# A change to a kernel

A Trainium2 kernel in raw Bass. Each change is traced through the code before it is run; then its result is given, and at the end why.

## The inputs

From the reference program:

~~~python
D_MODEL = 1024
BATCH = 1
SEQ = 256
DEPTH = 2
D_MIX = D_MODEL
HG_HEADS = 4
HG_DK = 64
HG_DV = 64
HG_QK = HG_HEADS * HG_DK
HG_W = HG_HEADS * HG_DV
GD_HEADS = 4
GD_DK = 128
GD_DV = 128
GD_QK = GD_HEADS * GD_DK
GD_W = GD_HEADS * GD_DV
RG_W = D_MIX - HG_W - GD_W
RG_BLOCKS = 4
RG_BD = RG_W // RG_BLOCKS
RG_C = 8.0
CONV_W = 4
D_FF = 2816
CHUNK = 64
EPS = 1e-6
SPLIT_SIZES = (HG_QK, HG_QK, HG_W, HG_W, GD_QK, GD_QK, GD_W, GD_W, GD_HEADS, GD_HEADS, RG_W, RG_W)
SPLIT_POINTS = tuple(int(p) for p in np.cumsum(SPLIT_SIZES)[:-1])
N_IN = int(sum(SPLIT_SIZES))
DEPTH_2 = 1
PLE_DIM = 256
RET_HEADS = 4
RET_QK_DIM = 256
RET_V_DIM = 512
RET_CHUNK = 128
RET_ROPE_BASE = 10000.0
DIL_GROUPS = ((128, 1), (512, 4), (2048, 16))
DIL_SLOTS = 8
DIL_HEAD_DIM = 64
DIL_BLOCK = 128
ROPE_THETA = 500000.0
ROPE_DIM = DIL_HEAD_DIM // 4
D_FF_2 = 4 * D_MODEL
RET_QK_W = RET_HEADS * RET_QK_DIM
RET_V_W = RET_HEADS * RET_V_DIM
DIL_HEADS = len(DIL_GROUPS) * DIL_SLOTS
def setup_inputs(seed=0):
    out = dict(first_inputs(seed))
    for name, value in second_inputs(seed + 1).items():
        if name != "x":
            out[name + "_2"] = value
    return out
def setup_inputs(seed=0):
    import zlib
    import numpy as np
    out = dict(_drawn_inputs(seed))
    spreads = {}
    factors = {'hg_norm_w': 4.696,
     'gd_norm_w': 3.373,
     'rg_br': 6.645,
     'rg_bi': 4.56,
     'norm_ffn2': 3.65,
     'b_gate_2': 8.0,
     'g_post_mix_2': 4.082,
     'g_pre_mlp_2': 12.963,
     'g_post_mlp_2': 19.656,
     'g_pre_ple_2': 33.549,
     'b_ple_gate_2': 64.0,
     'g_post_ple_2': 25.806}
    for name, (base, spread) in spreads.items():
        noise = np.random.default_rng([zlib.crc32(name.encode()), seed]).standard_normal(out[name].shape)
        drawn = base * np.exp(spread * noise) if base else spread * noise
        out[name] = jnp.asarray(drawn.astype(out[name].dtype))
    for name, factor in factors.items():
        out[name] = (out[name] * factor).astype(out[name].dtype)
    return out
~~~

## The kernel

This version passes the check below. Parts that the changes do not touch are left out, as marked.

~~~python
from contextlib import ExitStack
import numpy as np
import concourse.bass as bass
from concourse import mybir
ALU = mybir.AluOpType
ACT = mybir.ActivationFunctionType
AX = mybir.AxisListType
F32 = mybir.dt.float32
F32R = mybir.dt.float32r
I32 = mybir.dt.int32
P = 128
T = 256
NT = T // P
# ... lines 14 to 17 left out
PC = 256
PANEL = KD * PC
# ... lines 20 to 26 left out
RET_H, RET_QK, RET_V = 4, 256, 512
# ... lines 28 to 92 left out
def build(nc, ap, out, stop_at=None):
    ctx = ExitStack()
    with ctx:
# ... lines 96 to 98 left out
        def sem(name):
            if name not in sems:
                sems[name] = ctx.enter_context(nc.semaphore(name))
            return sems[name]
# ... lines 103 to 125 left out
        acc = ctx.enter_context(nc.psum_tensor("acc", [P, KD * T], F32))
        colb4 = ctx.enter_context(nc.psum_tensor("colb", [P, 4, 2 * T], F32))
        colb, aux = colb4[:, 0:3, :], colb4[:, 3, :]
        bank = [acc[:, 512 * i:512 * i + 512] for i in range(4)]
# ... lines 130 to 197 left out
        rv = view(4096, NT, RET_H * RET_V)
# ... lines 199 to 210 left out
        dtok = arena[:, 9216:9216 + 8 * PC].rearrange("p (s j n) -> p s j n", s=2, j=NT)
# ... lines 212 to 241 left out
        acc_reader = [None]
        def panel(src, kt, ncols, kind, xop, ready, **more):
            nonlocal n_col, n_act, n_dve, n_row
            r = dict(p=len(panels), src=src, kt=kt, nc=ncols, kind=kind, xop=xop, ready=ready, **more)
            if kind != "row" and early[0]:
                n_scaled[0] += 1
                r.update(xop=g_op(early[1]["ops"]), ready=[], gained=count["fill"] if early[0] == EARLY else None, scaled=n_scaled[0],
# ... lines 249 to 268 left out
        def wide(w, c0, ready, dst, between=None, fn=ACT.Copy):
            nonlocal n_col, n_act
            for half in range(2):
                if half and between:
                    between()
                get = (lambda kk, half=half: u_op(4 * half + kk))
                r = dict(p=len(panels), src=w[:, 4 * half:4 * half + 4, c0:c0 + 2 * PC], kt=KD // 2, nc=2 * PC, kind="W",
                         xop=get, ready=ready, half=half, c=n_col, by="act", dst=dst, fn=fn)
                panels.append(r)
                schedule.append(("panel", r))
            for m in range(NT):
                n_act += 1
                bank_users.append(("act", n_act))
                n_col += 1
            r["n"] = n_act
            return r
        def resident(w, xop, ready, dst):
            nonlocal n_col, n_act
            r = dict(p=len(panels), src=kpn(w), kt=2, nc=D, kind="P", xop=xop, ready=ready, c=n_col, by="act", dst=dst,
# ... lines 288 to 296 left out
        def step(name, **more):
            schedule.append((name, dict(panel=len(panels), nx=count["x"], op=len(ops), **more)))
# ... lines 299 to 318 left out
        def x_update(kind, **more):
            count["x"] += 1
            step("x_update", kind=kind, group=count["group"], first=0, **more)
            if kind in ("half", "whole"):
                acc_reader[0] = ("x_updated", 4 * count["x"])
            if kind == "post":
                count["normed"] += 1
                acc_reader[0] = ("acc_normed", 4 * count["normed"])
        def operand(src, ready):
            r = dict(r=len(ops), src=src, ready=ready)
# ... lines 329 to 337 left out
        def row_gemm_panel(w, i, r, first, last, base=None, woven=False, by_token=False):
            if r is not None:
                ready = [("op_ready", r["r"] + 1)]
                r["panel"] = len(panels)
                get = op_tiles(r)
            else:
                ready = base[0]
                get = (lambda kk, i=i: base[1](2 * i + kk))
            if first and acc_reader[0]:
                ready = ready + [acc_reader[0]]
            p = panel(kpn(w)[:, 2 * i:2 * i + 2, :], 2, D, "row", get, ready, first=first, last=last, woven=woven, by_token=by_token)
# ... lines 349 to 355 left out
        def two_banks(r, c0, pair):
            a = 0 if (c0 % 3 == 0) == (pair == 0) else 2
            r.update(both=n_both[0], banks=slice(a, a + 2),
                     free=[n for n in range(c0 - 3, c0) if n % 3 in (a, a + 1)] if r["c"] - c0 < 2 else None)
            n_both[0] += 1
            last_both[r["c"]] = n_both[0]
        def ffn(layer, gain, gate, up, down):
            f = pre_norm(gain, KD * layer)
            n = D_FF // PC
            todo = None
            first_both = None
            for i in range(n):
                g = panel(kpn(gate)[:, :, i * PC:(i + 1) * PC], KD, PC, "A", u_op, [("u_ready", 4 * f)],
# ... lines 369 to 379 left out
                u = panel(kpn(up)[:, :, i * PC:(i + 1) * PC], KD, PC, "A", u_op, [], by="dve",
# ... lines 381 to 395 left out
        def mixer(l):
            f = pre_norm("norm_mix", KD * l)
            w = kpn(ap["w_in"][l])
            ready = [("u_ready", 4 * f)]
            def cp(c0, n, kind, evac, by="act", **more):
                return panel(w[:, :, c0:c0 + n], KD, n, kind, u_op, ready, by=by, evac=evac, **more)["n"]
            def y_operand(i, ready):
                r = operand(u32[:, 2 * i:2 * i + 2, :].rearrange("p a b -> p (a b)"), [ready])
# ... lines 404 to 406 left out
            def gd_panel(i, **more):
                return cp(1024 + i * PC, PC, "A",
                          ("tap", gd_in[:, 2 * i:2 * i + 2, 3:], qkv[:, 2 * i:2 * i + 2, :], 48 * l + 36 + 2 * i), **more)
            b = cp(RGX0, PC, "A", ("copy", rg_in[:, :, 3:], 0))
            e = gd_panel(0)
            step("rg_conv", l=l, evac=b)
            def held(c0, dst):
                return panel(w[:, :, c0:c0 + PC], KD, PC, "A", u_op, ready, by="act", evac=("silu", dst), evac_later=True)
            f = cp(256, PC, "A", ("sigmoid", hf), split_first=True)
# ... lines 416 to 447 left out
            for n in range(4):
                step("hg_exponents", l=l, n=n)
            step("hg_q", l=l, evac=q["n"])
            d = cp(RGX0 + PC, PC, "A", ("gelu", rgate))
            step("rg_sweep", l=l)
            step("hg_powers", l=l, n=0)
            step("gd_x0", l=l)
            e = cp(512, PC, "B", ("copy", hv, 0), next_later=True)
            for n in (1, 2, 3):
                step("hg_powers", l=l, n=n)
            step("hg_first", l=l)
            step("rg_end", l=l, evac=d)
            n = 0
            for i in range(1, 7):
                step("gd_y", l=l, i=i)
                for half in range(2):
                    if n < 9 and (half == 0 or i <= 3):
                        step("hg_level", l=l, n=n, evac=e)
                        n += 1
                    if half == 0:
                        step("gd_z", l=l, i=i)
                    if n <= 9 and (half == 0 or i <= 3) and n + 3 < 8:
                        step("hg_exponents", l=l, n=n + 3)
                if i == 1:
                    y_rg = operand(u32[:, 6:8, :].rearrange("p a b -> p (a b)"), [("rg_y", l + 1)])
                    step("op_hi", r=y_rg)
                if i == 4:
                    step("op_lo", r=y_rg)
            acc_reader[0] = ("gd_solved", 2 * l + 2)
            woven = row_gemm_panel(ap["w_out"][l], 3, y_rg, True, False, woven=True)
            step("hg_out", l=l, woven=woven)
            step("gd_chunks", l=l)
            y_hg = y_operand(0, ("hg_y", l + 1))
            step("gd_norm", l=l)
            row_gemm_panel(ap["w_out"][l], 0, y_hg, False, False)
            tail_c[l] = n_col
            ready = [("gd_orstd", 2 * l + 1)]
            step("gd_out", l=l, i=0)
            y_gd = y_operand(1, ("gd_out", 2 * l + 1))
            e = cp(2560 + PC, PC, "A", ("silu", z[:, 2:4, :]))
            step("gd_out", l=l, i=1, evac=e)
            row_gemm_panel(ap["w_out"][l], 1, y_gd, False, False)
            y_gd = y_operand(2, ("gd_out", 2 * l + 2))
            row_gemm_panel(ap["w_out"][l], 2, y_gd, False, True)
            x_update("whole")
        for l in range(DEPTH):
            ffn(l, "norm_ffn1", ap["ffn1_gate"][l], ap["ffn1_up"][l], ap["ffn1_down"][l])
            if stop_at == "ffn1":
                break
            mixer(l)
            if stop_at == "mix":
                break
            ffn(l, "norm_ffn2", ap["ffn2_gate"][l], ap["ffn2_up"][l], ap["ffn2_down"][l])
            if stop_at == "layer":
                break
        def second_block():
            f = pre_norm("final_mix_2", 0, root="final_root")
            count["x"] += 1
            w = kpn(ap["w_in_2"][0])
            ready = [("u_ready", 4 * f)]
            def cp(c0, kind, evac):
                return panel(w[:, :, c0:c0 + PC], KD, PC, kind, u_op, ready, by="act", evac=evac)["n"]
            step("ret_tables", f=f)
            step("load_p")
            for i in range(8):
                e = cp(i * PC, "A", ("copy", rqk[:, 2 * i:2 * i + 2, :], 0))
                if i == 1:
                    step("final_squares")
                if i == 3:
                    step("final_strips")
                if i == 4:
                    step("final_total")
                if i == 5:
                    step("final_x")
                if i == 6:
                    step("ret_sines")
            step("rope", evac=e)
            step("dil_tables")
            for i in range(4):
                g = wide(w, 4096 + 2 * i * PC, ready, rg[:, :, 2 * i * PC:2 * (i + 1) * PC], fn=ACT.Silu)["n"]
# ... lines 528 to 535 stand in the diff
                for i in range(2):
                    r = operand(rt_banks[h][i], [("ret_turned", 2 * h + i + 1)])
# ... lines 538 to 556 stand in the diff
            ret_turn(2)
            step("ret_values", h=3, evac=e)
            ret_rows(1, 0)
            ret_rows(1, 1)
            ret_turn(3)
            step("dil_sines")
            for h in (2, 3):
                for i in range(2):
                    ret_rows(h, i)
            step("ya")
            acc_reader[0] = ("ya_ready", 1)
            base = 6144
            for i in range(6):
                r = wide(w, base + 2 * i * PC, ready, dtok[:, i % 2, :, :])
                r["tok"] = i
                step("dil_rope", i=i, evac=r["n"])
                if i:
                    step("dil_turn", i=2 * i - 2)
                    step("dil_turn", i=2 * i - 1)
            for i in range(3):
                if i == 2:
                    step("dil_first", units=(0, 1))
                e = wide(w, base + 3072 + 2 * i * PC, ready, av[:, :, 2 * i * PC:2 * (i + 1) * PC],
                         (lambda: step("dil_first", units=(2, 3))) if i == 2 else None)["n"]
                if i == 0:
                    step("dil_turn", i=10)
                    step("dil_turn", i=11)
            step("dil", evac=e)
            for i in range(4):
                r = panel(w[:, :, 10752 + i * PC:10752 + (i + 1) * PC], KD, PC, "A", u_op, [], by="act",
                          evac=("gate_bias", act_t[:, i % 2, :], "b_gate_2", 2 * i, i), in_dil=i == 0)
                step("gate_ya", i=i, evac=r["n"])
                if i == 1:
                    step("dil_end")
                if i == 2:
                    rs = [operand(u32[:, 2 * j:2 * j + 2, :].rearrange("p a b -> p (a b)"), [("dil_ot", j + 1)]) for j in range(2)]
                    for o in rs:
                        step("op_hi", r=o)
                        step("op_lo", r=o)
            for i in range(2):
                row_gemm_panel(ap["w_dil_out_2"][0], i, rs[i], i == 0, i == 1)
            step("yb")
            acc_reader[0] = ("yb_ready", 4)
            rs_dil = len(ops)
            rs = []
            for i in range(4):
                e = cp(11776 + i * PC, "A", ("gate_bias", sga[:, 2 * i:2 * i + 2, :], "b_gate_2", KD + 2 * i, None))
                step("mixed", i=i, evac=e, dil_op=rs_dil)
                r = operand(u32[:, 2 * i:2 * i + 2, :].rearrange("p a b -> p (a b)"), [("mixed_ready", i + 1)])
                step("op_hi", r=r)
                step("op_lo", r=r)
                rs.append(r)
            for i in range(4):
                if i == 3:
                    p_op = operand(p32[:, :, :].rearrange("p a b -> p (a b)"), [("p_loaded", 16)])
                    step("op_hi", r=p_op)
                    step("op_lo", r=p_op)
                row_gemm_panel(ap["w_o_2"][0], i, rs[i], i == 0, i == 3)
            n = norm_sum("acc")
            p_op["panel"] = len(panels)
            resident(ap["w_ple_in_2"][0], op_tiles(p_op), [("op_ready", p_op["r"] + 1)], ple_e)
            x_update("post", norm=n, gain="g_post_mix_2")
            if stop_at == "mix2":
                return
            f = pre_norm("g_pre_mlp_2", 0)
            todo = []
            for i in range(16):
                panel(kpn(ap["w_up_2"][0])[:, :, i * PC:(i + 1) * PC], KD, PC, "A", u_op,
                      [("u_ready", 4 * f)], by="act", evac=("relu", len(ops)))
                step("relu2", r=len(ops), evac=n_act)
                if i >= 3:
                    if i == 15:
                        step("acc_turn", n=count["turn"])
                    row_gemm_panel(ap["w_down_2"][0], i - 3, todo.pop(0), i == 3, False, by_token=i < 15)
                    if i == 14:
                        acc_out()
                r = operand(hid[:, len(ops) % 2, :], [("hid_ready", i + 1)] + [("panel_used", len(panels) + 1)] * (i == 0))
                todo.append(r)
                for o in todo if i == 1 else [r] if i else []:
                    step("op_hi", r=o)
# ... lines 637 to 644 left out
            for i in range(4):
                e = panel(kpn(ap["w_ple_gate_2"][0])[:, :, i * PC:(i + 1) * PC], KD, PC, "A", u_op,
# ... lines 647 to 682 left out
        def chunk_of(v, b):
            return v[:, 2 * PC * b:2 * PC * b + 2 * PC]
# ... lines 685 to 860 left out
        def _(pe):
            def mm(o, a, b, start=True, stop=True):
                return pe.matmul(o, a, b, start=start, stop=stop, skip_group_check=True)
            def row_part(r, part):
                wh = split_view(w_hi, r).rearrange("p (k n) -> p k n", k=r["kt"])
                wl = split_view(w_lo, r).rearrange("p (k n) -> p k n", k=r["kt"])
                op_ready = dict(r["ready"]).get("op_ready")
                if part == 1:
                    pe.wait_ge(sem("w_lo_ready"), r["p"] + 1)
                if part == 2 and op_ready:
                    pe.wait_ge(sem("op_ready"), op_ready)
                for kk in range(r["kt"]):
                    xh, xl = r["xop"](kk)
                    for i in range(4 if r["by_token"] else 0):
                        last = mm(bank[i], (xh, xh, xl)[part][:, P * (i // 2):P * (i // 2) + P],
                                  (wh, wl, wh)[part][:, kk, 2 * T * (i % 2):2 * T * (i % 2) + 2 * T],
                                  r["first"] and part == 0 and kk == 0, False)
                    for m in range(0 if r["by_token"] else KD):
                        last = mm(acc[:, T * m:T * m + T], (wh, wl, wh)[part][:, kk, P * m:P * m + P], (xh, xh, xl)[part],
                                  r["first"] and part == 0 and kk == 0 and m % 2 == 0, False)
                return last
            def col_part(r, part, b, stop=False):
                w = split_view((w_hi, w_hi, w_lo)[part], r).rearrange("p (k n) -> p k n", k=r["kt"])
                u_ready = dict(r["ready"]).get("u_ready")
                if r["p"] < 2:
                    if part != 1:
                        first_ready(pe, ("hi", "", "lo")[part], r["p"], b)
                elif part == 2 and b == 0:
                    pe.wait_ge(sem("w_lo_ready"), r["p"] + 1)
                if part == 1 and b == 1 and r.get("half") == 1 and r["p"] > 1:
                    parts_sum(r)
                if r.get("gained") and part == 1:
                    pe.wait_ge(sem("gained"), 4 * (r["gained"] - 1) + b + 1)
                if u_ready and part < 2:
                    pe.wait_ge(sem(("u_hi_ready", "u_ready")[part]), u_ready - 3 + b)
                for kk in (2 * b, 2 * b + 1):
                    if r.get("gained") and part == 0:
                        if kk == 0 and r.get("first_half"):
                            pe.wait_ge(sem("g_first"), r["first_half"])
                        elif kk == 1 or kk % 2 == 0:
                            pe.wait_ge(sem("g_hi_ready"), 4 * (r["gained"] - 1) + b + 1)
                    xh, xl = r["xop"](kk)
                    xo = (xh, xl, xh)[part]
                    for m in range(max(r["nc"] // P, 1)):
                        o, m_ = col_bank(r)[:, T * m:T * m + T], slice(P * m, P * m + P)
                        pair = (w[:, kk, m_], xo) if r["kind"] == "A" else (xo[:, m_], w[:, kk, :])
                        last = mm(o, *pair, part == 0 and kk == 0 and m == 0, stop and kk == 2 * b + 1)
                return last
            def two_bank_panel(r):
                if r["free"]:
                    for n in r["free"]:
                        evacuated(pe, n)
                else:
                    pe.wait_ge(sem("both_added"), r["both"] - 1)
                for name, v in r["ready"]:
                    pe.wait_ge(sem(name), v)
                o = colb4[:, r["banks"], :]
                wh, wl = (split_view(w, r).rearrange("p (k n) -> p k n", k=KD) for w in (w_hi, w_lo))
                pe.wait_ge(sem("w_hi_ready"), r["p"] + 1)
                for kk in range(KD):
                    for m in range(2):
                        mm(o[:, m, :].rearrange("p (a t) -> p a t", t=T), wh[:, kk, P * m:P * m + P], u_both[:, :, kk, :], kk == 0, False)
                pe.wait_ge(sem("w_lo_ready"), r["p"] + 1)
                for kk in range(KD):
                    for m in range(2):
                        last = mm(o[:, m, 0:T], wl[:, kk, P * m:P * m + P], u_hi[:, kk, :], False, kk == KD - 1)
                last.then_inc(sem("panel_used"), 1)
            def strips(o, n, b):
                pe.wait_ge(sem("sq_ready"), 4 * (n - 1) + b + 1)
                for kk in (2 * b, 2 * b + 1):
                    g = slice(32 * (kk % 4), 32 * (kk % 4) + 32)
                    last = mm(o[g, :], ones[:, 0:32], sq[:, kk, :], kk < 4, kk >= 2)
                return last
            def first_strips(b):
                pe.wait_ge(sem("sq_ready"), b + 1)
                for kk in (2 * b, 2 * b + 1):
                    g = slice(32 * (kk % 4), 32 * (kk % 4) + 32)
                    last = mm(aux[g, 0:T], ones[:, 0:32], sq[:, kk, :], kk < 4, kk >= 4)
                return last
            def gemm(r):
                p = r["p"]
                if r.get("in_dil"):
                    return
                if "both" in r:
                    two_bank_panel(r)
                    return
# ... lines 947 to 953 stand in the diff
                    col_bank_free(pe, r["c"] - 3)
                if p >= 2:
                    pe.wait_ge(sem("w_hi_ready"), p + 1)
                wh = split_view(w_hi, r).rearrange("p (k n) -> p k n", k=r["kt"])
                wl = split_view(w_lo, r).rearrange("p (k n) -> p k n", k=r["kt"])
                if r["kind"] == "row" and r["last"]:
                    pe.wait_ge(sem("w_lo_ready"), p + 1)
                    if op_ready:
                        pe.wait_ge(sem("op_ready"), op_ready)
                    for b in range(4):
                        for kk in range(r["kt"]):
                            xh, xl = r["xop"](kk)
                            for m in (2 * b, 2 * b + 1):
                                o, m_ = acc[:, T * m:T * m + T], slice(P * m, P * m + P)
                                mm(o, wh[:, kk, m_], xh, r["first"] and kk == 0 and m % 2 == 0, False)
                                mm(o, wh[:, kk, m_], xl, False, False)
                                last = mm(o, wl[:, kk, m_], xh, False, kk == r["kt"] - 1)
                        if b < 3:
                            last.then_inc(sem("acc_bank"), 1)
                elif r["kind"] == "row":
                    if op_ready:
                        pe.wait_ge(sem("op_hi_ready"), op_ready)
                    for part in range(1 if r["woven"] else 3):
                        last = row_part(r, part)
                    if r["woven"]:
                        return
                elif r["kind"] == "P":
                    pe.wait_ge(sem("w_lo_ready"), p + 1)
                    pe.wait_ge(sem("op_ready"), op_ready)
                    for i, o in enumerate([colb[:, (r["c"] + i) % 3, :] for i in range(3)] + [aux[:, :]]):
                        if i < 3:
                            col_bank_free(pe, r["c"] + i - 3)
                        else:
                            pe.wait_ge(sem("rstd_ready"), r["norm"])
                        for m in range(2):
                            for kk in range(2):
                                xh, xl = r["xop"](kk)
                                for part in range(3):
                                    last = mm(o[:, T * m:T * m + T], (wh, wh, wl)[part][:, kk, 2 * P * i + P * m:2 * P * i + P * m + P],
                                              (xh, xl, xh)[part], m == 0 and kk == 0 and part == 0, kk == 1 and part == 2)
                        if i < 3:
                            last.then_inc(sem("p_bank"), 1)
                elif r["kind"] == "W":
                    for ms in ((0, 1),) if r["half"] == 0 else ((0,), (1,)):
                        for part in range(3):
                            if part == 2:
                                pe.wait_ge(sem("w_lo_ready"), p + 1)
                            for m in ms:
                                if r["half"] == 0 and part == 0:
                                    col_bank_free(pe, r["c"] + m - 3)
                                o, m_ = colb[:, (r["c"] + m) % 3, :], slice(P * m, P * m + P)
                                for kk in range(r["kt"]):
                                    xh, xl = r["xop"](kk)
                                    last = mm(o, (xh, xl, xh)[part][:, m_], (wh, wh, wl)[part][:, kk, :],
                                              r["half"] == 0 and part == 0 and kk == 0,
                                              r["half"] == 1 and part == 2 and kk == r["kt"] - 1)
                        if ms == (0,):
                            last.then_inc(sem("wide_first"), 1)
                elif p < 2:
                    for b in range(4):
                        for part in ((0, 1, 2), (0, 2, 1))[p]:
                            last = col_part(r, part, b, b == 3)
                        if p == 0 and b < 3:
                            first_strips(b)
                        if p == 1 and b == 0:
                            parts_sum(r)
                else:
                    if r.get("by_chunk"):
                        for b in range(4):
                            col_part(r, 0, b)
                            col_part(r, 2, b)
                            if r.get("pair"):
                                if b == 0:
                                    col_bank_free(pe, r["pair"]["c"] - 3)
                                    pe.wait_ge(sem("w_hi_ready"), p + 2)
                                col_part(r["pair"], 0, b)
                        order = (1,)
                    elif r.get("paired"):
                        order = (1, 2)
                    else:
# ... lines 1034 to 1287 left out
            def ret_scores(r):
# ... lines 1289 to 1297 left out
                last.then_inc(sem("ret_scores"), 1)
            def ret_values(r):
# ... lines 1300 to 1302 left out
                if h == 0:
                    pe.wait_ge(sem(r["free"][0]), r["free"][1])
# ... lines 1305 to 1308 left out
                mm(y0, pr[:, 0:P], rv[:, 0, e]).then_inc(sem("ret_y"), 1)
                mm(y1, pr[:, P:T], rv[:, 0, e], True, False)
                mm(y1, pr[:, T:T + P], rv[:, 1, e], False, True).then_inc(sem("ret_y"), 1)
            def ret_turn(r):
                h = r["h"]
                if h == 2:
                    pe.wait_ge(sem("ret_p_ready"), RET_H)
                if h in (1, 3):
                    pe.wait_ge(sem("op_ready"), r["free"])
                pe.wait_ge(sem("ret_y_ready"), 2 * h + 2)
                for i in range(2):
                    for m in range(2):
                        for j in range(NT):
                            at = T * m + P * j
                            last = pe.transpose(rt_banks[h][i][:, at:at + P], ry[:, h % 2, j, P * (2 * i + m):P * (2 * i + m) + P], ident)
                    last.then_inc(sem("ret_turned"), 1)
            def dil_turn(r):
# ... lines 1326 to 1331 left out
                for j in range(NT):
                    d = dtok[:, i // 2 % 2, j, PC * (i % 2):PC * (i % 2) + PC]
# ... lines 1334 to 1407 left out
            run = {"panel": gemm, "final_strips": final_strips, "final_total": final_total, "gate_copies": gate_copies, "acc_turn": acc_turn, "norm_sum": norm_sum, "gd_strips": gd_strips, "rn_spread": rn_spread, "rg_gates": rg_gates,
                   "spread": spread, "gd_scores": gd_scores, "gd_x0": gd_x0, "gd_y": gd_y, "gd_z": gd_z,
                   "hg_level": hg_level, "hg_out": hg_out, "gd_chunks": gd_chunks, "gd_norm": gd_norm, "ret_scores": ret_scores,
                   "ret_values": ret_values, "ret_turn": ret_turn, "dil_turn": dil_turn, "dil_first": dil_first, "dil": dil,
# ... lines 1412 to 1419 left out
        def _(act):
# ... lines 1421 to 1442 left out
            def act_t_free(n):
                if n >= 2:
                    name, v = ops[n - 2]["ready"][0]
# ... lines 1446 to 1461 left out
            def copy_half(r):
# ... lines 1463 to 1466 left out
                else:
                    act.wait_ge(sem("op_ready"), n - 1)
                    act.wait_ge(sem("op_hi_ready"), n - 1)
# ... lines 1470 to 1653 left out
            def op_hi_(r):
                r = r["r"]
                for name, v in r["ready"]:
# ... lines 1657 to 1816 left out
            def ret_values(r):
# ... lines 1818 to 1865 left out
            run = {"panel": panel, "later": later, "gate_copies": gate_copies, "norm_sum": norm_sum, "final_squares": final_squares, "final_total": final_total, "acc_out": acc_out_, "ple_square": ple_square, "op_hi": op_hi_, "setup": setup, "gate_rows": gate_rows,
                   "gd_conv": gd_conv, "gd_ss": gd_ss, "rg_gates": rg_gates, "rg_scan": rg_scan, "spread": spread,
                   "hg_ln": hg_ln, "gate_exp": gate_exp, "v_silu": v_silu, "hg_powers": hg_powers, "hg_exponents": hg_exponents, "gd_x0": gd_x0, "gd_y": gd_y, "gd_z": gd_z, "hg_out": hg_out,
                   "gd_chunks": gd_chunks, "gd_norm": gd_norm, "ret_sines": ret_sines, "ret_values": ret_values,
# ... lines 1870 to 1876 left out
        def _(dve):
# ... lines 1878 to 1907 left out
            def panel(r):
# ... lines 1909 to 1931 left out
                if what[0] == "h":
# ... lines 1933 to 1937 left out
                    elif n >= 2:
                        dve.wait_ge(sem("op_hi_ready"), n - 1)
                        dve.wait_ge(sem("op_ready"), n - 1)
# ... lines 1941 to 1944 left out
            def relu2(r):
                dve.wait_ge(sem("act_evac"), r["evac"])
                n = r["r"]
                dve.wait_ge(sem("op_hi_ready"), n - 1)
                dve.wait_ge(sem("op_ready"), n - 1)
                tt(hid[:, n % 2, :], act_t[:, n % 2, :], act_t[:, n % 2, :], ALU.mult).then_inc(sem("hid_ready"), 1)
                split_lo_to(r["panel"] + 1)
            def op_lo_(r):
                r = r["r"]
                dve.wait_ge(sem("op_hi_ready"), r["r"] + 1)
# ... lines 1955 to 1958 left out
                tt(op_lo[:, s, :], src, op_hi[:, s, :].bitcast(F32), ALU.subtract).then_inc(sem("op_ready"), 1)
# ... lines 1960 to 2287 left out
            def ret_scores(r):
# ... lines 2289 to 2291 left out
                dve.wait_ge(sem("ret_scores"), h + 1)
                tt(rp[:, h, :], aux[:, 0:3 * P], dec[:, h, :], ALU.mult).then_inc(sem("ret_p_ready"), 1)
            def ret_values(r):
# ... lines 2295 to 2376 left out
            def mixed(r):
# ... lines 2378 to 2383 left out
                if i < 2:
                    dve.wait_ge(sem("op_hi_ready"), r["dil_op"])
                    dve.wait_ge(sem("op_ready"), r["dil_op"])
# ... lines 2387 to 2406 left out
            run = {"panel": panel, "norm_sum": norm_sum, "final_strips": final_strips, "final_x": final_x, "acc_out": acc_out_, "op_lo": op_lo_, "gained": gained, "x_update": x_update, "gate_rows": gate_rows,
# ... lines 2408 to 2410 left out
                   "ret_scores": ret_scores, "ret_values": ret_values, "ya": ya_,
# ... lines 2412 to 2463 left out
~~~

## The check

Each version is built for the chip and then run in the instruction-level simulator with its race detector on. The run must end, and the outputs must be finite and agree with the reference within bounds. A version can fail by a data race, a semaphore race, a deadlock, NaN or inf, wrong values, a read of memory that it has not written, or a refusal by the build. The simulator fills memory that was never written with NaN and refuses most reads of bytes that still belong to an earlier tile.

## Change 1, to the kernel above

~~~diff
--- before.py
+++ after.py
@@ -528,8 +528,8 @@
             rs = {}
             def ret_rows(h, i):
                 row_gemm_panel(ap["w_ret_out_2"][0], 2 * h + i, rs[h][i], h + i == 0, (h, i) == (RET_H - 1, 1))
-            def ret_wide(h):
-                return wide(w, 2048 + 2 * h * PC, ready, rv[:, :, 2 * h * PC:2 * (h + 1) * PC])["n"]
+            def ret_wide(h, between=None):
+                return wide(w, 2048 + 2 * h * PC, ready, rv[:, :, 2 * h * PC:2 * (h + 1) * PC], between)["n"]
             def ret_turn(h):
                 step("ret_turn", h=h, free=rs[h - 1][1]["r"] + 1 if h in (1, 3) else None)
                 rs[h] = []
@@ -538,19 +538,22 @@
                     step("op_hi", r=r)
                     step("op_lo", r=r)
                     rs[h].append(r)
-            step("ret_scores", h=0, evac=g)
+            def first_values():
+                step("ret_values", h=0, evac=e, free=acc_reader[0])
+                step("ret_scores", h=1)
+            def second_values():
+                ret_turn(0)
+                step("ret_values", h=1, evac=e)
+                step("ret_scores", h=2)
+            def second_turn():
+                ret_turn(1)
+                step("ret_scores", h=3)
             e = ret_wide(0)
-            step("ret_scores", h=1)
-            step("ret_values", h=0, evac=e, free=acc_reader[0])
-            e = ret_wide(1)
-            step("ret_scores", h=2)
-            ret_turn(0)
-            step("ret_values", h=1, evac=e)
-            e = ret_wide(2)
-            step("ret_scores", h=3)
-            ret_turn(1)
-            e = ret_wide(3)
-            acc_reader[0] = ("op_ready", rs[1][1]["r"] + 1)
+            step("ret_scores", h=0, evac=e)
+            e = ret_wide(1, first_values)
+            e = ret_wide(2, second_values)
+            e = ret_wide(3, second_turn)
+            acc_reader[0] = ("acc_free", rs[1][1]["r"] + 1)
             ret_rows(0, 0)
             step("ret_values", h=2, evac=e)
             ret_rows(0, 1)
@@ -947,7 +950,7 @@
                 late = ("u_ready", "op_ready")
                 for name, v in r["ready"]:
                     if name not in late:
-                        pe.wait_ge(sem(name), v)
+                        pe.wait_ge(sem("op_ready" if name == "acc_free" else name), v)
                 ready = dict(r["ready"])
                 op_ready = ready.get("op_ready")
                 if r["kind"] not in ("row", "W", "P") and r["c"] >= 3:
~~~

### Trace

1. The diff, in order.
 - `ret_wide` gains `between`, passed to `wide`, which calls it before panel half 1.
 - `ret_scores` h=0 moves behind `ret_wide(0)`, and its `evac` becomes that wide's count instead of `g`. It touches `aux`, `rp`, `ret_scores` and `ret_p_ready`.
 - `first_values`, `second_values` and `second_turn` put values, scores and turns between the halves of wides 1, 2 and 3. They touch the score bank, the y banks, `rt_banks`, `rv` and the operand slots.
 - The pair in `acc_reader` is renamed from `op_ready` to `acc_free`, and `gemm` maps that name back to the semaphore `op_ready`.

2. New order of the steps. W0h0, W0h1, scores0; W1h0, values0, scores1, W1h1; W2h0, turn0 with two operands, values1, scores2, W2h1; W3h0, turn1 with two operands, scores3, W3h1; then rows(0,0), values2, rows(0,1), turn2. The old order was scores0, W0, scores1, values0, W1, scores2, turn0, values1, W2, scores3, turn1, W3. The counts are unchanged: four scores, two values, four operands before the first row panel.

3. Closures: does `e` hold the right wide when the callback runs? `e = ret_wide(1, first_values)` assigns only after the call returns, so `first_values` reads the `e` of wide 0. `second_values` likewise reads the `e` of wide 1. Values h needs `rv` columns of wide h, so both are correct. `free=acc_reader[0]` is read inside wide 1, before the later assignment, so it is the same pair as before. `ret_turn(1)` reads `rs[0][1]`, which `ret_turn(0)` filled inside wide 2.

4. Can half 0 of a wide lose its partial sum during the inserted work? Wide half 0 starts banks `(c+m)%3` of `colb`, and half 1 adds with start False. With c advancing by 2 per wide, the banks are for example 0,1; then 2,0; then 1,2. A start in either bank on the same quadrants would clear its written bits, as the Trainium skill's PSUM page states. Scores go to `aux`, which is `colb4[:, 3, :]`, a separate bank.

5. Values 0 waits for `r["free"]`, the previous reader of `acc`, which points to `acc` banks for its outputs. Turns 0 and 1 are followed by an `acc` reader tied to operand `rs[1][1]`, so `rt_banks[0]` and `rt_banks[1]` also appear to lie in `acc`. Values 2 and 3 and turn 2 cannot use `acc` while rows accumulate, but these still come after wide 3 with `evac=e`. The exact y addresses and `rt_banks` are in left-out lines. On the printed evidence no open `colb` bank is touched.

6. Does the score bank get overwritten before the Vector engine reads it? DVE does `tt(rp[:, h, :], aux[:, 0:3 * P], ...)` after `ret_scores >= h+1` and increments `ret_p_ready`. The PE side's wait before the next score is left out. Values h between scores h and h+1 needs `rp[h]`, so it has to stand behind `ret_p_ready` h+1; the PE wait for that is in left-out lines. Swapping values 0 with scores 1 makes this ordering no weaker.

7. Y banks: values 1 overwrites what values 0 produced. `ret_turn(0)` stands just before it on PE and executes `pe.wait_ge(sem("ret_y_ready"), 2 * h + 2)`, value 2, so both evacuations of head 0 are done. `ret_turn(1)` waits for 4 before rows take over `acc`. Those two are explicit.

8. Turn banks: turn 1 waits `op_ready >= rs[0][1]+1`, after which both operands of head 0 have been read by ACT and DVE. `op_lo_` waits `op_hi_ready` first and then increments `op_ready`, so this one count covers both readers.

9. First row panel. Formerly `ready` held two `op_ready` pairs; the dictionary kept the larger, and `gemm` skipped both in its first loop because the name is late. PE waited only `op_hi_ready` before part 0, and the DVE read of the turn bank could be covered through the `w_lo_ready` of wide 3. Now the turn stands between the halves and half 1 may already be split, so that cover could be gone. With `acc_free` the loop issues `wait_ge(sem("op_ready"), rs[1][1]+1)` before the first `mm`. With operands numbered k to k+3, this waits k+4, while the dictionary gives k+1 for `op_hi_ready` and part 2. Operand k is ready well before k+4, so the lower value is harmless. No `sem("acc_free")` is created on this path. Other consumers of row `ready` names in print are only `gemm` and `row_part`. This suspicion closes on the new wait.

10. Deadlock at scores 0: PE may now wait for ACT evacuation of wide 0. That needs W0h0 and W0h1, both earlier on PE, and their weight splits belong to panel steps earlier on ACT and DVE. No edge leads back to scores 0.

11. Deadlock inside wide 1: values 0 needs the evacuation of wide 0, which is earlier. DVE handles scores 1 after values 0, as PE does. W1h1 needs `w_lo_ready`, which DVE gives at the latest in its own panel step, after scores 1. DVE's scores 1 needs only PE's scores 1, which precedes W1h1. The same runs for scores 3: turn 1 needs operands of head 0, queued within wide 2.

12. Operand slots: four operands were live before the first row panel in the old order as well, and the fifth still follows `ret_rows(0, 1)`. The slot demand is unchanged. The middle wait `wide_first` increments once per half 1, in PE order, and no inserted step increments it.

13. Did old scores 0 guard the write of `rv` against rope readers? Wide 0's evacuation formerly stood behind scores 0. Rope is scheduled before four `rg` wides, eight panels. Each of those needs `w_lo_ready` from DVE. The rope code is left out. `rv` spans arena words 4096 to 8192, and no printed rope scratch lies there.

14. Weighing. The riskiest new access is rows(0,0) overwriting the turn banks that DVE reads for operand `rs[1][1]`; the mapped `op_ready` wait closes it. The residual risk is an implicit ordering in left-out lines. The forecast is that the run ends with the same values.

Verdict before the run: it passes the check (chance of passing: 77 in 100).

### Result

The version passed the check. It also gave the right result on a Trainium2 chip.

## Why change 1 passed

A near version failed with a data race:

~~~text
PsumBankConflict: PSUM bank conflict (core 0): PE WRITE(acc) and the earlier DVE READ(acc) both use PSUM bank 2, partitions 0-31, and nothing orders them: the earlier instruction is DVE instruction #926 and engine PE is only synchronized with DVE instructions through #925.
Prior Instruction I-18736 : DVE TensorTensor wait:S[op_hi_ready]>=55 out=[dt.float32r@op_lo_set+1024:[[2048, 128], [1, 512]]] in=[dt.float32@acc_set+1024:[[2048, 128], [1, 512]], dt.float32@op_hi_set+1024:[[2048, 128], [1, 512]]] op=AluOpType.subtract  update:S[op_ready]++1
[cut]
~~~

From that version to this one:

~~~diff
--- before.py
+++ after.py
@@ -554,5 +554,5 @@
             e = ret_wide(2, second_values)
             e = ret_wide(3, second_turn)
-            acc_reader[0] = ("op_ready", rs[1][1]["r"] + 1)
+            acc_reader[0] = ("acc_free", rs[1][1]["r"] + 1)
             ret_rows(0, 0)
             step("ret_values", h=2, evac=e)
@@ -951,5 +951,5 @@
                 for name, v in r["ready"]:
                     if name not in late:
-                        pe.wait_ge(sem(name), v)
+                        pe.wait_ge(sem("op_ready" if name == "acc_free" else name), v)
                 ready = dict(r["ready"])
                 op_ready = ready.get("op_ready")
~~~

The weak place is the first `ret_rows(0, 0)`, whose first matmuls overwrite `acc`. The turned operands of head 1 may still be read there by DVE for the low part, in `tt(op_lo[:, s, :], src, ...)`.

In the near version `acc_reader` carried the name `op_ready`. `gemm` skips that name through `late`, and `dict(r["ready"])` turns it into `op_hi_ready >= rs[1][1]["r"] + 1` before part 0. The wait on `op_ready` comes only at part 2. The message shows this: the DVE subtract reads `acc_set+1024`, bank 2, after `op_hi_ready>=55`, and it increments `op_ready` itself. PE is synchronized only through #925, one short of #926. `op_lo_` waits for `r["r"] + 1`, so the reader is operand 54. Eleven operands per `ffn` and four per `mixer` make 52 over the two layers, if the left-out lines make no others, so operand 54 is `rs[1][0]`, the first of head 1. That the writer is the first row panel is likely; the message does not name it.

Renamed to `acc_free`, the pair passes the `late` test and is mapped back to `op_ready`. PE then waits for the subtracts of both operands of head 1 before any part, since the count `rs[1][1]["r"] + 1` also covers `rs[1][0]`.

In the kernel before the change the pair was weak too. There `ret_turn(1)` stood before both halves of the last wide, whose `w_lo_ready` waits likely covered the subtract. The change moves the turn between the halves. How far DVE splits ahead is in left-out lines.

The deciding rule, that PE must be ordered after the DVE read of that bank, comes from the message and the PSUM page.

The trace in hindsight. The forecast was right. Step 9 decided it: it found the skipped `late` name, the `op_hi_ready` wait before part 0, the lost cover of `w_lo_ready`, and the new wait on `rs[1][1]["r"] + 1`, which is k+4 for operands k to k+3. No printed line contradicts any step. Step 14 named only the read for `rs[1][1]`; the read in the message is most likely that for `rs[1][0]`, which the same wait covers.

Steps 5, 6, 7, 11, 12 and 13 rested partly on left-out lines: the y addresses and `rt_banks`, the PE wait before a score, the split schedule, the operand slots and the rope code. The pass settles those doubts for the simulator's race and deadlock checks, and the chip run gave the right result. The near version's message confirms that a turn bank lies in `acc`, as step 5 supposed, if the named subtract is the turned operand's.

To carry over. When work is moved between the halves of a panel, check which later semaphore wait used to cover its last reader. Check also whether a named wait is really issued before the first matmul or is deferred by a filter such as `late` to a weaker one.
